# A change to a kernel

A Trainium2 kernel in Tile. Each change is traced through the code before it is run; then its result is given, and at the end why.

## The inputs

From the reference program:

~~~python
D_MODEL = 2048
BATCH = 1
SEQ = 256
DEPTH = 2
HEAD_DIM = 128
ROPE_THETA = 10000.0
Q_BLK = 128
NSA_HEADS = 8
NSA_KV_HEADS = 2
NSA_GROUP = NSA_HEADS // NSA_KV_HEADS
CMP_LEN = 32
CMP_STRIDE = 16
SEL_LEN = 64
SEL_TOPK = 16
WIN = 512
SEL_FORCE = 1.0e4
SB_HEADS = 8
DIFF_HEADS = 8
LAMBDA_STD = 0.1
N_EVEN = (DEPTH + 1) // 2
N_ODD = DEPTH // 2
DEEPNORM_ALPHA = (2.0 * DEPTH) ** 0.25
DEEPNORM_BETA = (8.0 * DEPTH) ** -0.25
LN_EPS = 1e-5
RMS_EPS = 1e-5
A_Q = NSA_HEADS * HEAD_DIM
A_KV = NSA_KV_HEADS * HEAD_DIM
A_GATES = 3 * NSA_HEADS
B_W = SB_HEADS * HEAD_DIM
EVEN_SIZES = (A_Q, A_KV, A_KV, A_KV, A_KV, A_KV, A_KV, A_GATES, A_Q, B_W, B_W, B_W, B_W)
EVEN_IN = A_Q + 6 * A_KV + A_GATES + A_Q + 4 * B_W
EVEN_OUT = A_Q + B_W
C_W = DIFF_HEADS * 2 * HEAD_DIM
ODD_SIZES = (C_W, C_W, C_W, C_W)
ODD_IN = 4 * C_W
ODD_OUT = C_W
kernel_name = 'hybrid_nsa_stickbreak_diffattn_deepnorm'
_drawn_inputs = setup_inputs
def setup_inputs(seed: int = 0) -> dict:
    key = jax.random.key(seed)
    k = jax.random.split(key, 24)
    nrm = lambda kk, shape, sc: jax.random.normal(kk, shape, jnp.float32) * sc
    d = HEAD_DIM
    return {
        'x': nrm(k[0], (BATCH, SEQ, D_MODEL), 1.0),
        'ev_w_in': nrm(k[1], (N_EVEN, D_MODEL, EVEN_IN), D_MODEL ** -0.5),
        'ev_pe_k': nrm(k[2], (N_EVEN, CMP_LEN, d), 0.1),
        'ev_pe_v': nrm(k[3], (N_EVEN, CMP_LEN, d), 0.1),
        'ev_w1_k': nrm(k[4], (N_EVEN, CMP_LEN * d, d), (CMP_LEN * d) ** -0.5),
        'ev_w2_k': nrm(k[5], (N_EVEN, d, d), d ** -0.5),
        'ev_w1_v': nrm(k[6], (N_EVEN, CMP_LEN * d, d), (CMP_LEN * d) ** -0.5),
        'ev_w2_v': nrm(k[7], (N_EVEN, d, d), d ** -0.5),
        'ev_w_out': nrm(k[8], (N_EVEN, EVEN_OUT, D_MODEL), EVEN_OUT ** -0.5 * DEEPNORM_BETA),
        'ev_ln_g': 1.0 + nrm(k[9], (N_EVEN, D_MODEL), 0.02),
        'ev_ln_b': nrm(k[10], (N_EVEN, D_MODEL), 0.02),
        'od_w_in': nrm(k[11], (N_ODD, D_MODEL, ODD_IN), D_MODEL ** -0.5),
        'od_lq1': nrm(k[12], (N_ODD, d), LAMBDA_STD),
        'od_lk1': nrm(k[13], (N_ODD, d), LAMBDA_STD),
        'od_lq2': nrm(k[14], (N_ODD, d), LAMBDA_STD),
        'od_lk2': nrm(k[15], (N_ODD, d), LAMBDA_STD),
        'od_gn_g': 1.0 + nrm(k[16], (N_ODD, DIFF_HEADS * 2 * d), 0.02),
        'od_w_out': nrm(k[17], (N_ODD, ODD_OUT, D_MODEL), ODD_OUT ** -0.5 * DEEPNORM_BETA),
        'od_ln_g': 1.0 + nrm(k[18], (N_ODD, D_MODEL), 0.02),
        'od_ln_b': nrm(k[19], (N_ODD, D_MODEL), 0.02),
    }
def setup_inputs(seed=0):
    import zlib
    import numpy as np
    out = dict(_drawn_inputs(seed))
    spreads = {}
    factors = {'ev_pe_k': 8.0,
     'ev_pe_v': 8.0,
     'ev_w1_k': 7.295,
     'ev_w2_k': 7.713,
     'ev_ln_g': 2.714,
     'od_lq1': 3.571,
     'od_lk1': 3.935,
     'od_lq2': 5.347,
     'od_lk2': 5.36,
     'od_gn_g': 8.0,
     'od_ln_g': 2.843,
     'od_ln_b': 2.913}
    for name, (base, spread) in spreads.items():
        noise = np.random.default_rng([zlib.crc32(name.encode()), seed]).standard_normal(out[name].shape)
        drawn = base * np.exp(spread * noise) if base else spread * noise
        out[name] = __import__('jax').numpy.asarray(drawn.astype(out[name].dtype))
    for name, factor in factors.items():
        out[name] = (out[name] * factor).astype(out[name].dtype)
    return out
~~~

## The kernel

This version passes the check below.

~~~python
import math
from contextlib import ExitStack
import numpy as np
import concourse.bass as bass
import concourse.tile as tile
from concourse import mybir
from concourse._compat import with_exitstack
F32 = mybir.dt.float32
F32R = mybir.dt.float32r
AF = mybir.ActivationFunctionType
ALU = mybir.AluOpType
P = 128
SEQ = 256
DM = 2048
NK = DM // P
HD = 128
NT = SEQ // P
SCALE = HD ** -0.5
BIG = 1.0e30
ALPHA = 4.0 ** 0.25
LN_EPS = 1e-5
RMS_EPS = 1e-5
LAMBDA_INIT = 0.8 - 0.6 * math.exp(-0.3)
NCMP = 15
N_WARM = 9
_SIZES = (1024, 256, 256, 256, 256, 256, 256, 24, 1024, 1024, 1024, 1024, 1024)
_NAMES = ("qa", "kc", "vc", "ks", "vs", "kw", "vw", "ga", "gate_a", "qb", "kb", "vb", "gate_b")
_OFF = dict(zip(_NAMES, np.cumsum((0,) + _SIZES[:-1]).tolist()))
EV_WS = (["kc", "vc", "ks", "kw"], "qa", "qb", "kb", "gate_a", "gate_b")
EV_XS_W = 390
_CW = (("cosq", 256), ("sinq", 256), ("cosk", 256), ("sink", 256), ("mpos", 256), ("mneg", 256),
       ("mcmp", 30), ("rowv", 2), ("ident", 128))
_CO = {}
_o = 0
for _n, _w in _CW:
    _CO[_n] = (_o, _w)
    _o += _w
NCST = _o
def _constants():
    pos = np.arange(SEQ, dtype=np.float32)
    inv = np.float32(10000.0) ** (-np.arange(0, HD, 2, dtype=np.float32) / np.float32(HD))
    ang = (pos[:, None] * inv[None, :]).astype(np.float32)
    cos = np.cos(ang).T.astype(np.float32)
    sin = np.sin(ang).T.astype(np.float32)
    c = np.zeros((P, NCST), np.float32)
    def put(name, a):
        o, w = _CO[name]
        c[:, o:o + w] = a
    cc = np.concatenate([cos, cos], 0)
    ss = np.concatenate([sin, -sin], 0)
    put("cosq", cc * np.float32(-SCALE))
    put("sinq", ss * np.float32(-SCALE))
    put("cosk", cc)
    put("sink", ss)
    q = np.arange(P)[:, None]
    k = np.arange(P)[None, :]
    z = np.zeros((P, P), np.float32)
    put("mpos", np.concatenate([z, np.where(k > q, BIG, 0.0)], 1))
    put("mneg", np.concatenate([z, np.where(k >= q, -BIG, 0.0)], 1))
    t = np.arange(SEQ).reshape(NT, P).T[:, :, None]
    n = np.arange(NCMP)[None, None, :]
    put("mcmp", np.where(16 * n + 31 > t, BIG, 0.0).reshape(P, 30))
    put("rowv", np.where(t[:, :, 0] >= 31, 1.0, 0.0))
    put("ident", np.eye(P))
    return c
@with_exitstack
def hybrid_trunk(ctx: ExitStack, tc: tile.TileContext, a):
    nc = tc.nc
    PS = bass.MemoryType.PSUM
    cpool = ctx.enter_context(tc.tile_pool(name="cpool", bufs=1))
    wpool = ctx.enter_context(tc.tile_pool(name="wpool", bufs=1))
    upool = ctx.enter_context(tc.tile_pool(name="upool", bufs=1))
    work = ctx.enter_context(tc.tile_pool(name="work", bufs=1))
    small = ctx.enter_context(tc.tile_pool(name="small", bufs=4))
    pp = ctx.enter_context(tc.tile_pool(name="pp", bufs=1, space=PS))
    NU = 28
    nc.scalar.preload_act_table_set("natural_log_exp_and_others")
    NW = 12
    def unit(name, shape, dt=F32):
        return upool.tile([P] + list(shape), dt, tag="unit", bufs=NU, name=name)
    def wk(name, shape, parts=P, dt=F32):
        return work.tile([parts] + list(shape), dt, tag="w", bufs=NW, name=name)
    def acc(name):
        return pp.tile([P, 512], F32, tag="acc", bufs=3, name=name)
    def ps_s(name):
        return pp.tile([P, 512], F32, tag="s", bufs=2, name=name)
    def ps_t(name):
        return pp.tile([P, 512], F32, tag="t", bufs=2, name=name)
    def ps_o(name):
        return pp.tile([P, 512], F32, tag="o", bufs=1, name=name)
    zero = cpool.tile([P, 512], mybir.dt.bfloat16, name="zero")
    nc.vector.memset(zero, 0.0)
    idle = ps_o("idle")
    for _ in range(N_WARM):
        nc.tensor.matmul(idle, zero[:, :P], zero, start=True, stop=True)
    def split(h, l, src):
        nc.scalar.copy(h, src)
        nc.vector.tensor_sub(l, src, h.bitcast(F32))
    def mm3(o, lhs, rhs, start, stop):
        (ah, al), (bh, bl) = lhs, rhs
        nc.tensor.matmul(o, ah, bh, start=start, stop=False, skip_group_check=True)
        nc.tensor.matmul(o, ah, bl, start=False, stop=False, skip_group_check=True)
        nc.tensor.matmul(o, al, bh, start=False, stop=stop, skip_group_check=True)
    def raw_tile(n):
        return wpool.tile([P, 2048], F32, tag="wr", bufs=3, name="wr")[:, :n]
    def part(name, n):
        return wpool.tile([P, 1024], F32R, tag=name, bufs=4, name=name)[:, :n]
    def unit_part(name, n):
        return unit(name, [1024], F32R)[:, :n]
    def load_split(src, n, alloc=part, pieces=None, m=1):
        raw = raw_tile(n)
        if not pieces:
            nc.sync.dma_start(raw, src)
        out = []
        for s in range(2):
            h, l = alloc("wh", n // 2), alloc("wl", n // 2)
            w = n // 2 // m
            for j in range(m):
                d = slice((m * s + j) * w, (m * s + j + 1) * w)
                if pieces:
                    pieces(m * s + j)
                    nc.sync.dma_start(raw[:, d], src[:, d])
                split(h[:, j * w:(j + 1) * w], l[:, j * w:(j + 1) * w], raw[:, d])
            out.append((h, l))
        return out
    staged = []
    def tick():
        for g in staged[:2]:
            if next(g, g) is g:
                staged.remove(g)
    def drain():
        while staged:
            tick()
    def ws_block(src, ps, xh, xl):
        parts = load_split(src.rearrange("p k c -> p (k c)"), 2048)
        for k in range(NK):
            h, l = (t.rearrange("p (k c) -> p k c", c=P)[:, k % 8, :] for t in parts[k // 8])
            nc.tensor.matmul(ps, h, xh(k), start=(k == 0), stop=False)
            nc.tensor.matmul(ps, h, xl(k), start=False, stop=False)
            nc.tensor.matmul(ps, l, xh(k), start=False, stop=(k == NK - 1))
    def ws_pair(src, i, name, xh, xl):
        ps = acc(name)
        for c in range(2):
            ws_block(src[i + c], ps[:, c * SEQ:(c + 1) * SEQ], xh, xl)
            tick()
        return ps.rearrange("p (c t) -> p c t", c=2)
    def xs_parts(src, w, kc, alloc=part, pieces=None, m=1):
        return load_split(src[:, 4 * kc:4 * kc + 4, :].rearrange("p k c -> p (k c)"), 4 * w, alloc, pieces, m)
    def xs_mm(o, t, parts, half, k0, w, xh, xl, start, stop, c0=0):
        h, l = (p.rearrange("p (k c) -> p k c", c=w) for p in parts[half])
        s = slice(t * P, (t + 1) * P)
        cs = slice(c0, c0 + o.shape[1])
        for j in range(2):
            k = k0 + 2 * half + j
            nc.tensor.matmul(o, xh(k)[:, s], h[:, j, cs], start=(start and j == 0), stop=False)
            nc.tensor.matmul(o, xh(k)[:, s], l[:, j, cs], start=False, stop=False)
            nc.tensor.matmul(o, xl(k)[:, s], h[:, j, cs], start=False, stop=(stop and j == 1))
    def xs_group(src, w, name, xh, xl, ahead=None):
        ps = [acc(f"{name}{t}") for t in range(NT)]
        for kc in range(4):
            m = 2 if ahead and kc < 1 else 1
            parts = xs_parts(src, w, kc, part, ahead and (lambda j: ahead(kc, j * 2 // m, 2 // m)), m)
            for half in range(2):
                for t in range(NT):
                    xs_mm(ps[t][:, :w], t, parts, half, 4 * kc, w, xh, xl, kc + half == 0, kc + half == 4)
            tick()
        return ps
    def xs_apart(src, name, xh, xl, in_units, orders, ready, n_last=1):
        parts = [None] * 4
        for t in range(NT):
            n = n_last if t == NT - 1 else 1
            for c in range(n):
                w = 512 // n
                ps = acc(f"{name}{t}{c}")
                for i, kc in enumerate(orders[t]):
                    if parts[kc] is None:
                        parts[kc] = xs_parts(src, 512, kc, unit_part if kc in in_units else part)
                    for half in range(2):
                        xs_mm(ps[:, :w], t, parts[kc], half, 4 * kc, 512, xh, xl, i + half == 0, i + half == 4, c * w)
                    tick()
                ready(t, c * w, ps[:, :w])
    cst = cpool.tile([P, NCST], F32, name="cst")
    sml = cpool.tile([P, 112], F32, name="sml")
    def C(name):
        o, w = _CO[name]
        return cst[:, o:o + w]
    def new_lhs(name):
        return ([unit(f"{name}h{i}", [4, SEQ], F32R) for i in range(4)],
                [unit(f"{name}l{i}", [4, SEQ], F32R) for i in range(4)])
    def lhs_of(parts):
        return [lambda k, t=t: t[k // 4][:, k % 4, :] for t in parts]
    xT = new_lhs("xT")
    xh, xl = lhs_of(xT)
    xraw = [unit("xraw", [4, SEQ]) for _ in range(4)]
    def load_x(i, k, n):
        xr = xraw[i][:, k:k + n]
        nc.sync.dma_start(xr, a["xT"][:, 4 * i + k:4 * i + k + n, :])
        split(xT[0][i][:, k:k + n], xT[1][i][:, k:k + n], xr)
    first = xs_group(a["ev_xs"][0], EV_XS_W, "ev0_", xh, xl, load_x)
    ident = C("ident")
    rst1 = cpool.tile([P, 2, 256], F32, name="rst1")
    rst0 = cpool.tile([P, 2, 128], F32, name="rst0")
    for r in (rst1, rst0):
        nc.gpsimd.memset(r, 1.0)
        nc.gpsimd.memset(r[:, :, r.shape[2] - 1:], 0.0)
    rst = (rst0, rst1)
    nlam = cpool.tile([P, 1], F32, name="nlam")
    gn1 = cpool.tile([P, NK], F32, name="gn1")
    def load_constants():
        nc.sync.dma_start(cst, a["cst"])
        nc.sync.dma_start(sml, a["sml"])
        lqk = wk("lqk", [4, HD])
        nc.sync.dma_start(lqk, bass.AP(tensor=a["lqk"].tensor, offset=a["lqk"].offset, ap=[[0, P], [HD, 4], [1, HD]]))
        lsum = cpool.tile([P, 4], F32, name="lsum")
        ljunk = wk("ljunk", [HD])
        for i in range(2):
            nc.vector.scalar_tensor_tensor(ljunk, lqk[:, 2 * i], 1.0, lqk[:, 2 * i + 1], op0=ALU.mult, op1=ALU.mult,
                                           accum_out=lsum[:, i:i + 1])
        nc.scalar.activation(lsum[:, 2:4], lsum[:, 0:2], AF.Exp)
        nc.vector.scalar_tensor_tensor(nlam, lsum[:, 3:4], LAMBDA_INIT, lsum[:, 2:3], op0=ALU.subtract, op1=ALU.subtract)
        nc.vector.tensor_scalar(gn1, sml[:, 64:80], 1.0 - LAMBDA_INIT, None, op0=ALU.mult)
    def rope(ps, cos, sin, out):
        t1 = wk("rope1", [2, SEQ])
        t2 = wk("rope2", [2, SEQ])
        bc = lambda x: x[:, None, :].to_broadcast([x.shape[0], 2, SEQ])
        nc.vector.tensor_mul(t1, ps, bc(cos))
        nc.vector.tensor_mul(t2[0:64], ps[64:128], bc(sin[64:128]))
        nc.vector.tensor_mul(t2[64:128], ps[0:64], bc(sin[0:64]))
        nc.vector.tensor_add(out, t1, t2)
    def log_sigmoid_parts(g, w, tag):
        e = wk(tag, [512])[:, :w]
        nc.scalar.activation(e, g, AF.Abs)
        nc.scalar.activation(e, e, AF.Exp, scale=-1.0)
        nc.scalar.activation(e, e, AF.Ln, bias=1.0)
        return e
    def sigmoid_from(g, w):
        e = log_sigmoid_parts(g, w, "sg_e")
        nc.vector.scalar_tensor_tensor(e, g, 0.0, e, op0=ALU.min, op1=ALU.subtract)
        nc.scalar.activation(e, e, AF.Exp)
        return e
    def silu(g, w):
        e = sigmoid_from(g, w)
        s = wk("silu", [512])[:, :w]
        nc.vector.tensor_mul(s, e, g)
        return s
    def rsqrt(out, v, n, name):
        y = small.tile([P, n], F32, name=name + "y")
        u = small.tile([P, n], F32, name=name + "u")
        nc.scalar.activation(y, v, AF.Ln)
        nc.scalar.activation(y, y, AF.Exp, scale=-0.5)
        nc.vector.tensor_mul(u, y, y)
        nc.vector.tensor_mul(u, u, v)
        nc.vector.tensor_scalar(u, u, -0.5, 1.5, op0=ALU.mult, op1=ALU.add)
        nc.vector.tensor_mul(out, u, y)
    def softmax_rows(ps, n, mask, name):
        sm = wk(name, [2, 256])
        st = small.tile([P, 6], F32, name=name + "st")
        for c in range(2):
            nc.vector.tensor_tensor_reduce(out=sm[:, c, :n], in0=ps[:, c, :], in1=mask[:, 256 - n:], op0=ALU.add,
                                           op1=ALU.min, scale=1.0, scalar=3.0e38, accum_out=st[:, c:c + 1])
        for c in range(2):
            nc.scalar.activation(sm[:, c, :n], sm[:, c, :n], AF.Exp, scale=-1.0, bias=st[:, c:c + 1],
                                 accum_out=st[:, 2 + c:3 + c])
        nc.vector.reciprocal(st[:, 4:6], st[:, 2:4])
        return sm, st[:, 4:6]
    def transposed(p, t, ps):
        for k in range(t + 1):
            o = (t + k) * P
            nc.tensor.transpose(ps[:, o:o + P], p[:, k * P:(k + 1) * P], ident)
    def add_pv(o, v, pT, start, stop):
        nc.tensor.matmul(o, v(0), pT[:, 0:256], start=start, stop=False, skip_group_check=True)
        nc.tensor.matmul(o[:, P:], v(1), pT[:, 256:384], start=False, stop=stop, skip_group_check=True)
    ws, xs = a["ev_ws"], a["ev_xs"]
    vsw = [unit(f"vsw{i}", [NT, 512], F32R) for i in range(2)]
    vb = [unit(f"vb{i}", [NT, 512]) for i in range(2)]
    gat = cpool.tile([P, NT, 24], F32, name="gat")
    for g in range(4):
        if g == 2:
            load_constants()
        ps = first if g == 0 else xs_group(xs[g], EV_XS_W, f"ev{g}_", xh, xl)
        for t in range(NT):
            if g == 0:
                s = sigmoid_from(ps[t][:, :24], 24)
                nc.vector.tensor_copy(gat[:, t], s)
            c0 = 24 if g == 0 else 0
            while c0 < EV_XS_W:
                d = EV_XS_W * g + c0 - 24
                n = min(EV_XS_W - c0, 512 - d % 512)
                dst = slice(d % 512, d % 512 + n)
                if d < 512:
                    split(vsw[0][:, t, dst], vsw[1][:, t, dst], ps[t][:, c0:c0 + n])
                else:
                    nc.scalar.copy(vb[d // 512 - 1][:, t, dst], ps[t][:, c0:c0 + n])
                c0 += n
    gv = gat.rearrange("p t (h b) -> p t h b", b=3)
    gcmp = cpool.tile([P, NT, 8], F32, name="gcmp")
    nc.vector.tensor_mul(gcmp, gv[:, :, :, 0], C("rowv")[:, :, None].to_broadcast([P, NT, 8]))
    kvT = unit("kvT", [2, 2, SEQ])
    for i in range(2):
        ps = ws_pair(ws, 2 * i, f"kc{i}", xh, xl)
        nc.scalar.copy(kvT[:, i], ps)
    kr = [unit(f"kr{i}", [2, 2, SEQ], F32R) for i in range(2)]
    for i in range(2):
        ps = ws_pair(ws, 4 + 2 * i, f"kr{i}", xh, xl)
        k = wk("kr", [2, SEQ])
        rope(ps, C("cosk"), C("sink"), k)
        split(kr[0][:, :, i, :], kr[1][:, :, i, :], k)
    kcmpT = cpool.tile([P, 2, NCMP], F32, name="kcmpT")
    vcmp = [cpool.tile([NCMP, 2, HD], F32R, name=f"vcmp{i}") for i in range(2)]
    def compress(i):
        blk = unit("blk", [32, 30])
        base = kvT[:, i, 0, 0:1]
        src = bass.AP(tensor=base.tensor, offset=base.offset,
                      ap=[list(base.ap[0]), [1, 32], [SEQ, 2], [16, NCMP]])
        pe = sml[:, 32 * i:32 * i + 32]
        nc.vector.tensor_add(blk.rearrange("p l (h n) -> p l h n", h=2), src,
                             pe[:, :, None, None].to_broadcast([P, 32, 2, NCMP]))
        yield
        ps = ps_s("cmp1")
        for c in range(2):
            w1 = [unit("w1", [8, HD]) for _ in range(2)]
            for j in range(2):
                nc.sync.dma_start(w1[j], a["w1"][i, :, 16 * c + 8 * j:16 * c + 8 * j + 8, :])
            for l2 in range(16):
                l = 16 * c + l2
                j = l % 4
                nc.tensor.matmul(ps[32 * j:32 * j + 30, :HD], blk[:, l, :], w1[l2 // 8][:, l2 % 8, :],
                                 start=(l < 4), stop=(l >= 28), skip_group_check=True)
        hs = wk("cmph", [HD])
        h4 = wk("cmph4", [4, HD], 30)
        for j in range(4):
            nc.vector.tensor_copy(h4[:, j], ps[32 * j:32 * j + 30, :HD])
        nc.vector.tensor_add(h4[:, 0:2], h4[:, 0:2], h4[:, 2:4])
        nc.vector.tensor_add(h4[:, 0], h4[:, 0], h4[:, 1])
        e = h4[:, 2]
        nc.scalar.activation(e, h4[:, 0], AF.Abs)
        nc.scalar.activation(e, e, AF.Exp, scale=-1.0)
        nc.scalar.activation(e, e, AF.Ln, bias=1.0)
        nc.vector.scalar_tensor_tensor(e, h4[:, 0], 0.0, e, op0=ALU.min, op1=ALU.subtract)
        nc.scalar.activation(e, e, AF.Exp)
        nc.vector.tensor_mul(hs[:30], h4[:, 0], e)
        yield
        pt = ps_t("cmpt")
        nc.tensor.transpose(pt[:, :30], hs[:30], ident[:30, :30])
        hT = wk("cmphT", [30])
        nc.vector.tensor_copy(hT, pt[:, :30])
        w2 = wk("w2", [HD])
        nc.sync.dma_start(w2, a["w2"][i])
        yield
        ps2 = ps_s("cmp2")
        if i == 0:
            nc.tensor.matmul(ps2[:, :30], w2, hT, start=True, stop=True)
            nc.vector.tensor_copy(kcmpT.rearrange("p h n -> p (h n)"), ps2[:, :30])
        else:
            for h in range(2):
                nc.tensor.matmul(ps2[:NCMP, h * HD:(h + 1) * HD], hT[:, h * NCMP:(h + 1) * NCMP], w2,
                                 start=True, stop=True)
            split(*[z.rearrange("p h n -> p (h n)") for z in vcmp], ps2[:NCMP, :256])
    oT = new_lhs("oT")
    hold = []
    def nsa_proj(i):
        ps = ws_pair(ws, 8 + 2 * i, f"qa{i}", xh, xl)
        qc = wk("qc", [2, SEQ])
        nc.scalar.activation(qc, ps, AF.Copy, scale=-SCALE)
        qr = wk("qr", [2, SEQ])
        rope(ps, C("cosq"), C("sinq"), qr)
        qs = unit("qs", [2, 2, SEQ], F32R)
        split(qs[:, 0], qs[:, 1], qr)
        return qc, qs
    def nsa_attn(i, qc, qs):
        kv = i // 2
        sc = ps_s("sc")
        scv = sc[:, :60].rearrange("p (h t n) -> p h t n", h=2, t=NT)
        for h in range(2):
            for t in range(NT):
                nc.tensor.matmul(scv[:, h, t, :], qc[:, h, t * P:(t + 1) * P], kcmpT[:, kv, :], start=True, stop=True)
        pc = small.tile([P, 4, NCMP], F32, name="pc", bufs=2)
        stc = small.tile([P, 12], F32, name="stc")
        m2 = C("mcmp")[:, None, :].to_broadcast([P, 2, 30])
        nc.vector.tensor_add(pc.rearrange("p (h t) n -> p h (t n)", h=2), sc[:, :60].rearrange("p (h x) -> p h x", h=2), m2)
        bc4 = lambda x: x[:, :, None].to_broadcast([P, 4, NCMP])
        nc.vector.tensor_reduce(stc[:, 0:4], pc, op=ALU.min, axis=mybir.AxisListType.X)
        nc.vector.tensor_sub(pc, pc, bc4(stc[:, 0:4]))
        nc.scalar.activation(pc, pc, AF.Exp, scale=-1.0)
        nc.vector.tensor_reduce(stc[:, 4:8], pc, op=ALU.add, axis=mybir.AxisListType.X)
        nc.vector.reciprocal(stc[:, 8:12], stc[:, 4:8])
        nc.vector.tensor_mul(stc[:, 8:12].rearrange("p (h t) -> p h t", h=2),
                             stc[:, 8:12].rearrange("p (h t) -> p h t", h=2),
                             gcmp[:, :, 2 * i:2 * i + 2].rearrange("p t h -> p h t"))
        nc.vector.tensor_mul(pc, pc, bc4(stc[:, 8:12]))
        def scores(h):
            hh = 2 * i + h
            out = []
            for t in range(NT):
                n = (t + 1) * P
                s = ps_s("ss")[:, :2 * n].rearrange("p (b n) -> p b n", b=2)
                mm3(s, [qs[:, j, h, t * P:(t + 1) * P] for j in range(2)], [z[:, kv, :, :n] for z in kr], True, True)
                p, r = softmax_rows(s, n, C("mpos"), "sm")
                nc.vector.tensor_mul(r, r, gv[:, t, hh, 1:3])
                for b in range(2):
                    nc.vector.tensor_scalar(p[:, b, :n], p[:, b, :n], r[:, b:b + 1], None, op0=ALU.mult)
                out.append(p)
            return out
        def turned(h, p):
            p0, p1 = ps_t("pT0").rearrange("p (b q) -> p b q", b=2), ps_t("pT1")[:, :256].rearrange("p (b q) -> p b q", b=2)
            for b in range(2):
                nc.tensor.transpose(p0[:, b, :P], p[0][:, b, :P], ident)
                nc.tensor.transpose(p0[:, b, P:], p[1][:, b, :P], ident)
                nc.tensor.transpose(p1[:, b], p[1][:, b, P:], ident)
            split(pk0[0][:, :, h], pk0[1][:, :, h], p0)
            split(pk1[0][:, :, h], pk1[1][:, :, h], p1)
        p0 = scores(0)
        yield
        tc_ = ps_t("tcmp")
        for x in range(4):
            nc.tensor.transpose(tc_[:NCMP, x * P:(x + 1) * P], pc[:, x, :], ident)
        pcT = [wk(f"pcT{j}", [2 * SEQ], NCMP, F32R) for j in range(2)]
        split(*pcT, tc_[:NCMP, :])
        pk0 = [unit(f"pk0{j}", [2, 2, SEQ], F32R) for j in range(2)]
        pk1 = [wk(f"pk1{j}", [2, 2, P], P, F32R) for j in range(2)]
        turned(0, p0)
        p1 = scores(1)
        yield
        turned(1, p1)
        yield
        po = ps_o("po")
        late = po.rearrange("p (h t) -> p h t", h=2)[:, :, P:]
        v = lambda k, b: [z[:, k, b * 256 + kv * HD:b * 256 + (kv + 1) * HD] for z in vsw]
        for b in range(2):
            mm3(po, v(0, b), [z[:, b].rearrange("p h q -> p (h q)") for z in pk0], b == 0, False)
            mm3(late, v(1, b), [z[:, b] for z in pk1], False, False)
        mm3(po, [z[:, kv] for z in vcmp], pcT, False, True)
        po = po.rearrange("p (h t) -> p h t", h=2)
        if i % 2 == 0:
            hold.append(unit("hold", [4, SEQ]))
        nc.scalar.copy(hold[-1][:, 2 * (i % 2):2 * (i % 2) + 2], po)
    def sb_proj(i):
        ps = ws_pair(ws, 16 + 2 * i, f"qb{i}", xh, xl)
        qb = wk("qc", [2, SEQ])
        nc.scalar.activation(qb, ps, AF.Copy, scale=SCALE)
        ps = ws_pair(ws, 24 + 2 * i, f"kb{i}", xh, xl)
        kb = wk("qr", [2, SEQ])
        nc.scalar.copy(kb, ps)
        return qb, kb
    def sb_attn(i, qb, kb):
        a = []
        for t in range(NT):
            n = (t + 1) * P
            zp = ps_s("sz")[:, :2 * n]
            for h in range(2):
                nc.tensor.matmul(zp[:, h * n:(h + 1) * n], qb[:, h, t * P:(t + 1) * P], kb[:, h, :n],
                                 start=True, stop=True)
            z = wk("sbz", [512])[:, :2 * n]
            z3 = z.rearrange("p (h n) -> p h n", h=2)
            nc.vector.tensor_add(z3, zp.rearrange("p (h n) -> p h n", h=2),
                                 C("mneg")[:, None, 256 - n:].to_broadcast([P, 2, n]))
            e = log_sigmoid_parts(z, 2 * n, "sbe")
            nc.vector.scalar_tensor_tensor(e, z, 0.0, e, op0=ALU.max, op1=ALU.add)
            cum = wk("sbc", [512])[:, :2 * n]
            nc.vector.tensor_tensor_scan(cum[:, ::-1], rst[t].rearrange("p h n -> p (h n)")[:, ::-1], e[:, ::-1], 0.0,
                                         op0=ALU.mult, op1=ALU.add)
            nc.vector.tensor_sub(z, z, cum)
            nc.scalar.activation(z, z, AF.Exp)
            a.append(z3)
        yield
        yield
        aT = []
        for h in range(2):
            pT = ps_t(f"pTb{h}")
            for t in range(NT):
                transposed(a[t][:, h], t, pT)
            pTs = wk(f"pTs{h}", [384])
            nc.scalar.copy(pTs, pT[:, :384])
            aT.append(pTs)
        yield
        po = ps_o("po").rearrange("p (h t) -> p h t", h=2)
        for h in range(2):
            hh = 2 * i + h
            v = lambda k: vb[hh // 4][:, k, hh % 4 * HD:(hh % 4 + 1) * HD]
            add_pv(po[:, h, :], v, aT[h], True, True)
        if i % 2 == 0:
            hold.append(unit("hold", [4, SEQ]))
        nc.scalar.copy(hold[-1][:, 2 * (i % 2):2 * (i % 2) + 2], po)
    def gate_pair(i):
        ps = ws_pair(ws, 32 + 2 * i, f"gate{i}", xh, xl)
        s = silu(ps.rearrange("p c t -> p (c t)"), 512)
        sl = slice(2 * (i % 2), 2 * (i % 2) + 2)
        nc.vector.tensor_mul(s, s, hold[i // 2][:, sl].rearrange("p c t -> p (c t)"))
        split(oT[0][i // 2][:, sl].rearrange("p c t -> p (c t)"), oT[1][i // 2][:, sl].rearrange("p c t -> p (c t)"), s)
    steps = [(nsa_proj, nsa_attn, i) for i in range(4)] + [(sb_proj, sb_attn, i) for i in range(4)]
    for n, (proj, attn, i) in enumerate(steps):
        now = proj(i)
        if n < 2:
            staged.append(compress(n))
        if n == 0:
            first = now
        elif n == 1:
            staged.append(attn(0, *first))
            staged.append(attn(1, *now))
        else:
            staged.append(attn(i, *now))
    for i in range(8):
        gate_pair(i)
    def cols(halves, c):
        return halves[c // 2][:, c % 2 * 512:(c % 2 + 1) * 512]
    def load_gb(g_src, b_src):
        gb = []
        for src in (g_src, b_src):
            us = [unit("lngb", [1024]) for _ in range(2)]
            for j in range(2):
                nc.sync.dma_start(us[j], src[j * 1024:(j + 1) * 1024].partition_broadcast(P))
            gb.append(us)
        return gb
    def out_layer(wout, lhs, resid, name, finish, g=None, n_last=1):
        oh, ol = lhs_of(lhs)
        stats = [small.tile([P, 8, 6], F32, name=f"bn{t}", bufs=2) for t in range(NT)]
        count = [0] * NT
        def ready(c, t, c0, ps):
            n = ps.shape[1]
            r = cols(resid[t], c)[:, c0:c0 + n]
            nc.vector.scalar_tensor_tensor(r, r, ALPHA, ps, op0=ALU.mult, op1=ALU.add)
            nc.vector.bn_stats(stats[t][:, count[t]], r)
            count[t] += 1
            end = c == 3 and c0 + n == 512
            if end:
                mv = small.tile([P, 8], F32, name="mv")
                nc.vector.bn_aggr(mv[:, 0:2], stats[t][:, :count[t]])
                mean, var, y, ve, u, rstd, nmr = (mv[:, j:j + 1] for j in range(7))
                nc.scalar.activation(y, var, AF.Ln, bias=eps)
                nc.vector.tensor_scalar(ve, var, LN_EPS, None, op0=ALU.add)
                nc.scalar.activation(y, y, AF.Exp, scale=-0.5)
                nc.vector.scalar_tensor_tensor(u, y, ve, y, op0=ALU.mult, op1=ALU.mult)
                nc.vector.scalar_tensor_tensor(nmr, mean, -1.0, y, op0=ALU.mult, op1=ALU.mult)
                nc.vector.tensor_scalar(u, u, -0.5, 1.5, op0=ALU.mult, op1=ALU.add)
                nc.vector.tensor_mul(nmr, nmr, u)
                nc.vector.tensor_mul(rstd, u, y)
            if g is not None:
                nc.vector.tensor_mul(r, r, cols(g, c)[:, c0:c0 + n])
            if end:
                f = finish(t, rstd, nmr)
                next(f)
                staged.append(f)
        for c in range(3):
            ps = xs_group(wout[c], 512, f"{name}{c}_", oh, ol)
            for t in range(NT):
                ready(c, t, 0, ps[t])
        xs_apart(wout[3], f"{name}3_", oh, ol, (0, 1), ((0, 1, 2, 3), (2, 3, 0, 1)),
                 lambda t, c0, ps: ready(3, t, c0, ps), n_last)
    eps = cpool.tile([P, 1], F32, name="eps")
    nc.vector.memset(eps, LN_EPS)
    resid = []
    for t in range(NT):
        x = [unit(f"x{t}", [1024]) for _ in range(2)]
        for j in range(2):
            nc.sync.dma_start(x[j], a["x"][t * P:(t + 1) * P, j * 1024:(j + 1) * 1024])
        resid.append(x)
    yT = new_lhs("yT")
    def normalise(t, scale, bias):
        for c in range(4):
            r = cols(resid[t], c)
            nc.scalar.activation(r, r, AF.Identity, scale=scale, bias=bias)
        yield
        ts = slice(t * P, (t + 1) * P)
        for c in range(4):
            pt = ps_t("yt")
            y = wk("yt", [4, P])
            for k in range(4):
                nc.tensor.transpose(pt[:, k * P:(k + 1) * P], cols(resid[t], c)[:, k * P:(k + 1) * P], ident)
            for k in range(4):
                j = 4 * c + k
                nc.vector.tensor_scalar(y[:, k], pt[:, k * P:(k + 1) * P], sml[:, 80 + j:81 + j], sml[:, 96 + j:97 + j],
                                        op0=ALU.mult, op1=ALU.add)
            split(yT[0][c][:, :, ts], yT[1][c][:, :, ts], y)
            yield
    out_layer(a["ev_wo"], oT, resid, "eo", normalise)
    yh, yl = lhs_of(yT)
    ws, xs = a["od_ws"], a["od_xs"]
    v1 = [[unit(f"v1_{g}", [NT, 512], F32R) for _ in range(2)] for g in range(4)]
    xs_apart(xs[0], "odv0_", yh, yl, (2, 3), ((0, 1, 2, 3),) * 2, lambda t, c0, ps: split(*[z[:, t] for z in v1[0]], ps))
    def scale_resid(g, b):
        for c in range(4):
            for t in range(NT):
                r = cols(resid[t], c)
                nc.vector.tensor_mul(r, r, cols(g, c))
                nc.vector.tensor_add(r, r, cols(b, c))
                yield
    staged.append(scale_resid(*load_gb(a["ev_g"], a["ev_b"])))
    for g in range(1, 4):
        ps = xs_group(xs[g], 512, f"odv{g}_", yh, yl)
        for t in range(NT):
            split(*[z[:, t] for z in v1[g]], ps[t])
    o1 = []
    rms = cpool.tile([P, 8, NT], F32, name="rms")
    def diff_proj(h):
        ps = ws_pair(ws, 4 * h, f"q{h}", yh, yl)
        q = wk("qr", [2, SEQ])
        rope(ps, C("cosq"), C("sinq"), q)
        ps = ws_pair(ws, 4 * h + 2, f"k{h}", yh, yl)
        k = wk("qc", [2, SEQ])
        rope(ps, C("cosk"), C("sink"), k)
        ks = unit("ks", [2, 2, SEQ], F32R)
        split(ks[:, 0], ks[:, 1], k)
        q1 = wk("q1", [2, 2, P], P, F32R)
        split(q1[:, 0], q1[:, 1], q[:, :, P:])
        return q, k, q1, ks
    def diff_attn(h, q, k, q1, ks):
        yield
        ps_ = []
        for t in range(NT):
            n = (t + 1) * P
            s = ps_s("sd")[:, :2 * n].rearrange("p (b n) -> p b n", b=2)
            for c in range(2):
                if t == 0:
                    nc.tensor.matmul(s[:, c], q[:, c, :P], k[:, c, :P], start=True, stop=True)
                else:
                    mm3(s[:, c], [q1[:, j, c] for j in range(2)], [ks[:, j, c] for j in range(2)], True, True)
            p, r = softmax_rows(s, n, C("mpos"), "sm")
            nc.vector.tensor_mul(r[:, 1:2], r[:, 1:2], nlam)
            nc.scalar.activation(p[:, 1, :n], p[:, 1, :n], AF.Copy, scale=r[:, 1:2])
            nc.vector.scalar_tensor_tensor(p[:, 0, :n], p[:, 0, :n], r[:, 0:1], p[:, 1, :n], op0=ALU.mult, op1=ALU.add)
            ps_.append(p[:, 0])
        yield
        yield
        aT = ps_t("aT")
        for t in range(NT):
            transposed(ps_[t], t, aT)
        aTs = [wk(f"aTs{j}", [384], P, F32R) for j in range(2)]
        split(*aTs, aT[:, :384])
        yield
        po = ps_o("po").rearrange("p (t e) -> p t e", t=NT)
        vv = lambda kt: [z[:, kt, (h % 2) * 256:(h % 2) * 256 + 256] for z in v1[h // 2]]
        aa = lambda j: [z[:, j * P:(j + 1) * P] for z in aTs]
        mm3(po[:, 0], aa(0), vv(0), True, True)
        mm3(po[:, 1], aa(1), vv(0), True, False)
        mm3(po[:, 1], aa(2), vv(1), False, True)
        if h % 2 == 0:
            o1.append(unit("o1", [NT, 512]))
        o = o1[-1][:, :, (h % 2) * 256:(h % 2) * 256 + 256]
        nc.vector.tensor_copy(o, po)
        ss = small.tile([P, NT], F32, name="ss")
        for t in range(NT):
            sq = wk("sq", [256])
            nc.scalar.activation(sq, po[:, t], AF.Square, accum_out=ss[:, t:t + 1])
        nc.vector.tensor_scalar(ss, ss, 1.0 / 256.0, RMS_EPS, op0=ALU.mult, op1=ALU.add)
        rsqrt(rms[:, h], ss, NT, "rms")
    for h in range(8):
        staged.append(diff_attn(h, *diff_proj(h)))
    oT = new_lhs("oT1")
    def gate_group(g):
        ps = xs_group(xs[4 + g], 512, f"odg{g}_", yh, yl)
        sg = []
        for t in range(NT):
            s = silu(ps[t], 512)
            for j in range(2):
                sl = slice(j * 256, j * 256 + 256)
                nc.vector.scalar_tensor_tensor(s[:, sl], o1[g][:, t, sl], rms[:, 2 * g + j, t:t + 1], s[:, sl],
                                               op0=ALU.mult, op1=ALU.mult)
            sg.append(s)
        return sg
    def gate_out(g, sg):
        yield
        for j in range(2):
            pt = ps_t("ot").rearrange("p (b t) -> p b t", b=2)
            for b in range(2):
                for t in range(NT):
                    c = 2 * j + b
                    nc.tensor.transpose(pt[:, b, t * P:(t + 1) * P], sg[t][:, c * P:(c + 1) * P], ident)
            for b in range(2):
                c = 2 * j + b
                gs = gn1[:, 4 * g + c:4 * g + c + 1]
                nc.scalar.activation(oT[0][g][:, c], pt[:, b], AF.Copy, scale=gs)
                nc.vector.scalar_tensor_tensor(oT[1][g][:, c], pt[:, b], gs, oT[0][g][:, c].bitcast(F32),
                                               op0=ALU.mult, op1=ALU.subtract)
    for g in range(4):
        staged.append(gate_out(g, gate_group(g)))
    drain()
    g, b = load_gb(a["od_g"], a["od_b"])
    def store(t, scale, bias):
        last = t == NT - 1
        us = [None] * 4
        if last:
            us = [None, ps_s("u1"), ps_s("u2"), ps_t("u3")]
            diag = wk("diag", [P])
            for c in range(1, 4):
                nc.tensor.matmul(us[c], ident, cols(b, c), start=True, stop=False)
            nc.vector.tensor_scalar(diag, ident, bias, None, op0=ALU.mult)
            for c in range(1, 4):
                nc.tensor.matmul(us[c], diag, cols(g, c), start=False, stop=True)
        yield
        for c in range(4):
            r = cols(resid[t], c)
            u = us[c]
            if u is None:
                u = wk("u", [512])
                nc.vector.scalar_tensor_tensor(u, cols(g, c), bias, cols(b, c), op0=ALU.mult, op1=ALU.add)
            n = 256 if last and c == 3 else 512
            for j in range(0, 512, n):
                nc.vector.scalar_tensor_tensor(r[:, j:j + n], r[:, j:j + n], scale, u[:, j:j + n],
                                               op0=ALU.mult, op1=ALU.add)
                nc.sync.dma_start(a["out"][t * P:(t + 1) * P, c * 512 + j:c * 512 + j + n], r[:, j:j + n])
            yield
    out_layer(a["od_wo"], oT, resid, "oo", store, g, 2)
    drain()
def _layout(x, ev_w_in, ev_pe_k, ev_pe_v, ev_w1_k, ev_w2_k, ev_w1_v, ev_w2_v, ev_w_out, ev_ln_g, ev_ln_b,
            od_w_in, od_lq1, od_lk1, od_lq2, od_lk2, od_gn_g, od_w_out, od_ln_g, od_ln_b):
    f = lambda z: np.ascontiguousarray(np.asarray(z))
    def grouped(w, width):
        n = w.shape[1] // width
        return f(w.reshape(NK, P, n, width).transpose(2, 1, 0, 3))
    x = np.asarray(x)[0]
    w = np.asarray(ev_w_in)[0]
    col = lambda n: w[:, _OFF[n]:_OFF[n] + _SIZES[_NAMES.index(n)]]
    ws_cols = [col(n) for n in ("kc", "vc", "ks", "kw", "qa", "qb", "kb", "gate_a", "gate_b")]
    xs_cols = [col(n) for n in ("ga", "vs", "vw", "vb")]
    wo = np.asarray(od_w_in)[0]
    q, k, v, g = (wo[:, i * DM:(i + 1) * DM] for i in range(4))
    qk = np.concatenate([q.reshape(DM, 8, 256), k.reshape(DM, 8, 256)], axis=2).reshape(DM, 2 * DM)
    return {
        "x": f(x),
        "xT": f(x.T.reshape(NK, P, SEQ).transpose(1, 0, 2)),
        "cst": _constants(),
        "sml": f(np.concatenate([np.asarray(ev_pe_k)[0].T, np.asarray(ev_pe_v)[0].T,
                                 np.asarray(od_gn_g)[0].reshape(NK, P).T,
                                 np.asarray(ev_ln_g)[0].reshape(NK, P).T,
                                 np.asarray(ev_ln_b)[0].reshape(NK, P).T], axis=1)),
        "lqk": f(np.concatenate([np.asarray(z) for z in (od_lq1, od_lk1, od_lq2, od_lk2)], axis=0)),
        "ev_ws": grouped(np.concatenate(ws_cols, axis=1), P),
        "ev_xs": grouped(np.concatenate(xs_cols, axis=1), EV_XS_W),
        "w1": f(np.stack([np.asarray(z)[0].reshape(32, P, HD).transpose(1, 0, 2) for z in (ev_w1_k, ev_w1_v)])),
        "w2": f(np.stack([np.asarray(z)[0] for z in (ev_w2_k, ev_w2_v)])),
        "ev_wo": grouped(np.asarray(ev_w_out)[0], 512),
        "ev_g": f(np.asarray(ev_ln_g)[0]),
        "ev_b": f(np.asarray(ev_ln_b)[0]),
        "od_ws": grouped(qk, P),
        "od_xs": grouped(np.concatenate([v, g], axis=1), 512),
        "od_wo": grouped(np.asarray(od_w_out)[0], 512),
        "od_g": f(np.asarray(od_ln_g)[0]),
        "od_b": f(np.asarray(od_ln_b)[0]),
    }
def build(arrays):
    import concourse.bacc as bacc
    nc = bacc.Bacc("TRN2", target_bir_lowering=False, num_devices=1)
    aps = {n: nc.dram_tensor(f"in_{n}_dram", v.shape, mybir.dt.from_np(v.dtype), kind="ExternalInput").ap()
           for n, v in arrays.items()}
    aps["out"] = nc.dram_tensor("out_0_dram", (SEQ, DM), F32, kind="ExternalOutput").ap()
    with tile.TileContext(nc) as tc:
        hybrid_trunk(tc, aps)
    return nc
def kernel(**inputs):
    from concourse.bass_utils import run_bass_kernel_spmd as run
    arrays = _layout(**inputs)
    nc = build(arrays)
    r = run(nc, [{f"in_{n}_dram": v for n, v in arrays.items()}], core_ids=[0])
    return r.results[0]["out_0_dram"].reshape(1, SEQ, DM)
~~~

## The check

Each version is built for the chip and then run in the instruction-level simulator with its race detector on. The run must end, and the outputs must be finite and agree with the reference within bounds. A version can fail by a data race, a semaphore race, a deadlock, NaN or inf, wrong values, a read of memory that it has not written, or a refusal by the build. The simulator fills memory that was never written with NaN and refuses most reads of bytes that still belong to an earlier tile. Tile gives a tile its slot at its first write; tiles of one tag take their slots in the order in which the code first writes them, while other ready work may be reordered; a deadlock over slots is found when the kernel is built. The race detector takes semaphore waits and drains, with what follows from them, as order. Queue order serves between TensorE's matmuls and transposes, except in the row-tile case below; on another engine it does not order a compute instruction's write after an earlier compute instruction's read, whatever the distance. It also counts as data races, when nothing orders them, two engines on one PSUM bank and 32-partition quadrant, reads included; two matmuls from different row tiles of one tiling mode into one bank and quadrant; and two Pool instructions in which different Q7 cores both read or both write the same 16 partitions, the cores being counted from each operand's start partition. A wait on an engine's compute instruction covers its earlier compute instructions. Most reads of SBUF or PSUM bytes last written under another tensor's name are refused, padding included.

## Change 1, to the kernel above

~~~diff
--- before.py
+++ after.py
@@ -23,6 +23,7 @@
 LAMBDA_INIT = 0.8 - 0.6 * math.exp(-0.3)
 NCMP = 15
 N_WARM = 9
+LIMIT = 3
 _SIZES = (1024, 256, 256, 256, 256, 256, 256, 24, 1024, 1024, 1024, 1024, 1024)
 _NAMES = ("qa", "kc", "vc", "ks", "vs", "kw", "vw", "ga", "gate_a", "qb", "kb", "vb", "gate_b")
 _OFF = dict(zip(_NAMES, np.cumsum((0,) + _SIZES[:-1]).tolist()))
@@ -125,7 +126,7 @@
         return out
     staged = []
     def tick():
-        for g in staged[:2]:
+        for g in staged[:LIMIT]:
             if next(g, g) is g:
                 staged.remove(g)
     def drain():
@@ -160,9 +161,11 @@
         for kc in range(4):
             m = 2 if ahead and kc < 1 else 1
             parts = xs_parts(src, w, kc, part, ahead and (lambda j: ahead(kc, j * 2 // m, 2 // m)), m)
-            for half in range(2):
-                for t in range(NT):
-                    xs_mm(ps[t][:, :w], t, parts, half, 4 * kc, w, xh, xl, kc + half == 0, kc + half == 4)
+            order = [(half, t) for half in range(2) for t in range(NT)]
+            if not ahead:
+                order.sort(key=lambda z: z[1])
+            for half, t in order:
+                xs_mm(ps[t][:, :w], t, parts, half, 4 * kc, w, xh, xl, kc + half == 0, kc + half == 4)
             tick()
         return ps
     def xs_apart(src, name, xh, xl, in_units, orders, ready, n_last=1):
@@ -316,6 +319,7 @@
         nc.vector.tensor_add(blk.rearrange("p l (h n) -> p l h n", h=2), src,
                              pe[:, :, None, None].to_broadcast([P, 32, 2, NCMP]))
         yield
+        yield
         ps = ps_s("cmp1")
         for c in range(2):
             w1 = [unit("w1", [8, HD]) for _ in range(2)]
@@ -339,6 +343,7 @@
         nc.vector.scalar_tensor_tensor(e, h4[:, 0], 0.0, e, op0=ALU.min, op1=ALU.subtract)
         nc.scalar.activation(e, e, AF.Exp)
         nc.vector.tensor_mul(hs[:30], h4[:, 0], e)
+        yield
         yield
         pt = ps_t("cmpt")
         nc.tensor.transpose(pt[:, :30], hs[:30], ident[:30, :30])
@@ -411,6 +416,7 @@
             split(pk1[0][:, :, h], pk1[1][:, :, h], p1)
         p0 = scores(0)
         yield
+        yield
         tc_ = ps_t("tcmp")
         for x in range(4):
             nc.tensor.transpose(tc_[:NCMP, x * P:(x + 1) * P], pc[:, x, :], ident)
@@ -420,6 +426,7 @@
         pk1 = [wk(f"pk1{j}", [2, 2, P], P, F32R) for j in range(2)]
         turned(0, p0)
         p1 = scores(1)
+        yield
         yield
         turned(1, p1)
         yield
@@ -693,7 +700,7 @@
             if u is None:
                 u = wk("u", [512])
                 nc.vector.scalar_tensor_tensor(u, cols(g, c), bias, cols(b, c), op0=ALU.mult, op1=ALU.add)
-            n = 256 if last and c == 3 else 512
+            n = 256 if last and c in (0, 3) else 512
             for j in range(0, 512, n):
                 nc.vector.scalar_tensor_tensor(r[:, j:j + n], r[:, j:j + n], scale, u[:, j:j + n],
                                                op0=ALU.mult, op1=ALU.add)
~~~

### Trace

1. Hunks in order.
- H1 adds `LIMIT = 3`.
- H2: `tick` advances `staged[:3]`; this changes the code order of the stages of `compress`, `nsa_attn`, `sb_attn`, `diff_attn`, with all their tags.
- H3: without `ahead`, `xs_group` orders its matmuls by `t` into `ps[t]` (tag "acc").
- H4, H5: two extra yields in `compress`, before `cmp1` and before `cmpt`.
- H6, H7: two extra yields in `nsa_attn`, after `scores(0)` and after `scores(1)`.
- H8: `store` also halves the output DMA for c = 0 of the last t.

2. H3. The stable sort gives (half, t) = (0,0), (1,0), (0,1), (1,1). `ps[0]` and `ps[1]` are two live PSUM tiles. For each t, kc=0 half 0 (start) still precedes half 1, so each sum keeps its order. The stop test `kc + half == 4` is met at kc=3, half 1. Closed.

3. H8. c=0, t=1: j = 0, 256 read `r[:, 0:256]`, `r[:, 256:512]` and the same columns of `u`, which the line above writes over all 512 columns. The DMAs name disjoint columns of `out`. This is sound.

4. Stage lengths. `compress` now takes six calls: blk, empty, cmp1, empty, transpose, cmp2 with removal. `nsa_attn` takes six: S1 (`sc`, `pc`, `scores(0)`), empty, S2 (`tcmp`, `pcT`, `pk0`, `pk1`, `turned(0)`, `scores(1)`), empty, `turned(1)`, S3 (`po`, `hold`) with removal. `sb_attn` keeps four: S1, empty, `aT`, `po`. `ws_pair` ticks twice, so `nsa_proj` gives 2 ticks, `sb_proj` 4, `gate_pair` 2. The slice `staged[:3]` is a copy taken at the start of a tick.

5. Tick schedule (c = compress, a = nsa_attn, s = sb_attn; number after the dot is the call).
- n=0: nothing staged; c0 is appended.
- n=1: T1 c0.1, T2 c0.2; then [c0, c1, a0, a1].
- n=2: T3 c0.3, c1.1, a0.1; T4 c0.4, c1.2, a0.2; a2 appended.
- n=3: T5 c0.5, c1.3, a0.3; T6 c0.6, c1.4, a0.4; a3 appended.
- n=4: T7 c1.5, a0.5, a1.1; T8 c1.6, a0.6, a1.2; T9 a1.3, a2.1; T10 a1.4, a2.2, a3.1.
- Correction to T9: a3 is already staged, so the list is [a1, a2, a3]: T9 a1.3, a2.1, a3.1; T10 a1.4, a2.2, a3.2; s0 appended.
- n=5: T11 a1.5, a2.3, a3.3; T12 a1.6, a2.4, a3.4; T13 a2.5, a3.5, s0.1; T14 a2.6, a3.6, s0.2.
- n=6: T15 s0.3, s1.1; T16 s0.4, s1.2; T17 s1.3; T18 s1.4.
- n=7: T19 to T22 run s2; s3 runs at T23 to T26 inside `gate_pair(0)` and `gate_pair(1)`.

6. Who writes `kcmpT` before its first read? The read is in a0.1 at T3: `nc.tensor.matmul(scv[:, h, t, :], qc[...], kcmpT[:, kv, :], start=True, stop=True)`. The only write is `nc.vector.tensor_copy(kcmpT.rearrange("p h n -> p (h n)"), ps2[:, :30])` in c0.6 at T6. Before the change c0 took four calls and ended at T4, while `staged[:2]` was [c0, c1] at T3 and T4; a0 began at T5, after the write. Now the read is traced three ticks ahead of the write. Tile draws dependencies from access history, so the matmul has no writer to depend on and the later copy is ordered after it. `kcmpT` is read with no write under that name. Tile gives a slot at a tile's first write; how it treats a tile read before that is not printed.

7. `vcmp`: written by the `split` in c1.6 at T8, read by `mm3(po, [z[:, kv] for z in vcmp], pcT, ...)` in a0.6, later in the same tick since c1 stands before a0. Closed. `hold`: a0.6 appends, a1.6 uses `hold[-1]`; a2.6 precedes a3.6 at T14; s0.4 (T16) precedes s1.4; s3.4 at T26 precedes `gate_pair(7)`. The indices hold.

8. Do the 12 slots of tag "w" suffice with longer lifetimes? A slot frees only after its tile's last access, read or write. Count the tiles still to be read at each point.
- After n=1: qc0, qc1. T3: c0.3 adds `h4`, `e` inside it, `hs`; a0.1 adds two `sm` and ends qc0. Live: qc1, hs0, 2 sm.
- After proj 2: qc2 added. T5: hT0, w2 replace hs0; hs1; a0.3 adds 2 `pcT`, 2 `pk1`, 2 new `sm`, ends the old `sm`. Live: qc1, qc2, hT0, w2, hs1, 6 = 11. During a0.3 the two old `sm` live until `turned(0)`: 5 + 2 + 4 = 11 before the new pair. It fits.
- T6 frees hT0, w2: 9. proj 3 writes `qc` (10), then `rope` writes t1, t2 (12), then `qr` by `nc.vector.tensor_add(out, t1, t2)`: a 13th slot.

9. Can a slot free for that `qr`? Held: qc1, qc2, qc3, hs1, a0's 2 `pcT`, 2 `pk1`, 2 `sm`, t1, t2. t1 and t2 are read by the add itself. Later work may be reordered: the transpose of hs1 in c1.5, `nc.tensor.transpose(pt[:, :30], hs[:30], ...)`, needs only a "t" bank, and `pT0`, `pT1` of `turned(0)` are released by splits into tiles that already have slots. That frees hs1. `turned(1)` could likewise free the `sm`. This point alone does not force a deadlock.

10. The worst point is T11. After T10 and `sb_proj(0)`: a1 holds 6, a2 and a3 hold 2 `sm` each, qb0 and kb0 are live: 12. `sb_proj(1)` writes qb1 after T12, so T11 starts at 12.
- a1.5 frees 2: 10. a2.3 writes 2 `pcT` (12), then `pk1` needs two more before its splits finish. `turned(0)` transposes free a2's old `sm` before `split(pk1...)`: 10, then 12 with `pk1`. The new `sm` of `scores(1)` need 14; a1.6 (`po`, `hold`) needs no "w" tile and can run early, freeing 4: 8, then 10.
- a3.3: `pcT` 12, old `sm` freed 10, `pk1` 12. Its new `sm` need a 13th. Held: qb0, kb0, a2's six, a3's four. a2.5 `turned(1)` needs "t" banks in write order; no "t" tile lies between, and `pk0`, `pk1` have slots. It can free a2's two `sm`. Only reordering avoids the deadlock; whether the scheduler's `unit` slots (28) also allow it cannot be counted fully.

11. Odd layer. `diff_attn` has five calls, four ticks per `diff_proj`, so at most two are staged; `normalise`, `scale_resid`, `gate_out`, `store` likewise never reach three. H2 changes nothing there.

12. Weighing. The read of `kcmpT` in step 6 comes at T3 on every schedule, 30 fp32 per partition never written under that name, feeding a matmul; it is certain. The slot pressure of steps 9 and 10 would stop the build first if it closed a cycle, but each tight point had an escape by reordering, so it is only possible. A refusal by the builder for a tile without a slot is unseen behaviour. The version is expected to fail on the unwritten read of `kcmpT`, with NaN in the scores as the alternative form of the same fault.

Verdict before the run: it reads memory that it has not written, or goes out of bounds (chance of passing: 2 in 100).

### Result

The version read memory that it had not written, or went out of bounds.

~~~text
RuntimeError: Attempt to read data for sbuf tensor kcmpT_1239 (id: 165) accessed memory that's uninitialized
~~~

## Trying a fix

Step 6 found this: `kcmpT_1239` is the tile that a0.1 reads at T3, before c0.6 writes it, after the `LIMIT` change. A repair must finish `compress(0)` first. Staging both earlier, with one tick, keeps every new yield and three-deep ticking.

~~~diff
--- before.py
+++ after.py
@@ -496,8 +496,8 @@
         split(oT[0][i // 2][:, sl].rearrange("p c t -> p (c t)"), oT[1][i // 2][:, sl].rearrange("p c t -> p (c t)"), s)
     steps = [(nsa_proj, nsa_attn, i) for i in range(4)] + [(sb_proj, sb_attn, i) for i in range(4)]
+    staged.extend([compress(0), compress(1)])
+    tick()
     for n, (proj, attn, i) in enumerate(steps):
         now = proj(i)
-        if n < 2:
-            staged.append(compress(n))
         if n == 0:
             first = now
~~~

The added tick and four projection ticks give each `compress` five calls, so both end at T3 ahead of a0.1. Attention starts at T3, T4, T5 and T9; a3.6 precedes s0.4 at T14, keeping `hold`. Tag "w" is the risk: `scores(1)` of a1 and `qc` of projection 3 need slots beyond 12 unless a0.5 and a0.6 run early. Their "t" and "o" banks permit that, so a pass is likelier than a deadlock. Chance of passing: 77 in 100.

The patched version passed the check.

The pass confirms that the build found slots for this staging and that no unwritten read remains; the patched version was not run on a chip. The patch cures the fault and gives up no part of the change. `compress` starts earlier, ahead of `nsa_proj(0)`, and as it ends earlier, `nsa_attn(1)` and `nsa_attn(2)` start at T4 and T5 instead of T7 and T9. The order still rests on counting ticks, with no slack: the write and the first read share T3. `vcmp`, likewise written at T3, is first read at T8.

## Why change 1 failed

Dependencies follow the order in which the code is traced, so a read traced before the write has no writer to wait for. In the passing kernel `staged[:2]` held both `compress` generators until the write at tick 4, and `nsa_attn(0)` began at tick 5. Without the added yields `LIMIT = 3` would still read at tick 3 (not run).

The code settles that a chip is harmed: heads 0 and 1 would score against stale SBUF bytes instead of the compressed keys.

The trace in hindsight. Step 6 decided it, on the tick schedule of step 5, which recounts correctly once its own correction to T9 is applied.

Step 12 is false in "30 fp32 per partition never written": the early read is `kcmpT[:, kv, :]` with kv = 0, which is 15 fp32 per partition. Only `nsa_attn(0)` reads early, since `nsa_attn(1)` starts at T7. Step 1 is false in listing `diff_attn` among the generators whose order H2 changes: at most two are staged in the odd layer, as step 11 counts.

Steps 6 and 12 left open how the builder treats a tile read before its first write. The simulator's message shows that the build accepted it. It also settles steps 9 and 10 for the failing version: the build found no slot deadlock. The patched version still advances up to three generators per tick, so the width of the window alone was not the fault. What it lacks is the early read.

To carry over. When a change alters how many staged generators advance per tick, or moves their yields, list the ticks and check that each tile passed between generators is written in code order before its first read. An order that held only through the width of the staging window can be lost when the window grows.
